# Multi-stage transformer with gated linear, latent, mixed and cross attention

A Trainium2 kernel in Tile, and a series of changes to it. Each change is traced through the code, then its result is given.

The kernel runs a sequence of stages over a 512-token stream and a 256-token context: a gated linear attention stage, latent attention with eight heads, mixer and cross-attention stages, feed-forward stages and a final stage. Most projections go through `dense`, where `weights` produces hi and lo F32R parts and `mm3` adds three products into a PSUM tile that the scalar and vector engines read out. The stages use pools whose tags hold a fixed number of slots, and `Tags.tile` picks the tag from the tile's name when that name is listed. Python generators such as `project`, `finish`, `probs` and `values` are interleaved by `zipgen`, which fixes the code order of the heads' work. The framework derives the semaphores from tile accesses, and a slot passes to the next tile of its tag once every access to the old one has finished.

## The inputs

The reference program's inputs, by name, type and shape:

~~~text
x: float32 [1, 512, 1024]
c: float32 [1, 1024]
ctx: float32 [1, 256, 1024]
c_ctx: float32 [1024]
w_ada: float32 [2, 1024, 6144]
b_ada: float32 [2, 6144]
norm_mix: float32 [2, 1024]
norm_ffn: float32 [2, 1024]
gla_w_in: float32 [1, 1024, 3072]
gla_gate_w1: float32 [1, 2, 1024, 16]
gla_gate_w2: float32 [1, 2, 16, 512]
gla_gate_b: float32 [1, 2, 512]
gla_out_norm: float32 [1, 256]
gla_w_out: float32 [1, 1024, 1024]
mla_w_down: float32 [1, 1024, 704]
mla_q_lora_norm: float32 [1, 384]
mla_kv_lora_norm: float32 [1, 256]
mla_w_uq: float32 [1, 384, 1536]
mla_w_ukv: float32 [1, 256, 2048]
mla_q_norm: float32 [1, 192]
mla_k_norm: float32 [1, 192]
mla_w_out: float32 [1, 1024, 1024]
ffn_w_up: float32 [2, 1024, 5632]
ffn_conv_w: float32 [2, 3, 5632]
ffn_conv_b: float32 [2, 5632]
ffn_w_down: float32 [2, 2816, 1024]
mem_2: float32 [1, 256, 1024]
norm_mix_2: float32 [2, 1024]
w_in_2: float32 [2, 1024, 8004]
rel_bias_a_2: float32 [2, 8, 320]
lambda_vecs_2: float32 [2, 4, 64]
subln_b_2: float32 [2, 128]
w_up_a_2: float32 [2, 512, 1024]
w_up_b_2: float32 [2, 512, 1024]
w_up_c_2: float32 [2, 512, 1024]
w_out_2: float32 [2, 1024, 1024]
norm_cross_2: float32 [2, 1024]
w_q_x_2: float32 [2, 1024, 256]
w_kv_x_2: float32 [2, 1024, 512]
w_o_x_2: float32 [2, 256, 1024]
norm_ffn_2: float32 [2, 1024]
w_gu_2: float32 [2, 1024, 5632]
w_down_2: float32 [2, 2816, 1024]
mem_norm_2: float32 [1024]
final_norm_2: float32 [1024]
~~~

## The kernel

This version passes the check below. Parts that the changes do not touch are left out, as marked.

~~~python
import math
from contextlib import ExitStack, contextmanager
import numpy as np
import concourse.bass as bass
import concourse.bacc as bacc
import concourse.tile as tile
from concourse import mybir
from concourse.bass_utils import run_bass_kernel_spmd
F32 = mybir.dt.float32
F32R = mybir.dt.float32r
I32 = mybir.dt.int32
BF16 = mybir.dt.bfloat16
AF = mybir.ActivationFunctionType
ALU = mybir.AluOpType
AX = mybir.AxisListType
PSUM = bass.MemoryType.PSUM
P = 128
D = 1024
KC = 8
TX = 512
TC = 256
TT = TX + TC
EPS = 1e-6
NEG = -1e30
VEC_COLS = {}
# ... lines 26 to 28 left out
    def add(name, m):
        nonlocal n
        cols[name] = n
        n += m
# ... lines 33 to 57 left out
VC, NVEC = _vec_layout()
C_ID, C_SEL, C_CORN, C_MASK, NCONST = 0, 128, 136, 264, 268
PE_PERM = np.array([a * 32 + h * 16 + f for h in range(2) for a in range(2) for f in range(16)])
# ... lines 61 to 110 left out
def _tm(w, nc):
    w = np.asarray(w)
    k, c = w.shape
    m = 1024 // nc
    a = w.reshape(k // 128 // m, m, 128, c // nc, nc).transpose(3, 0, 2, 1, 4)
    return np.ascontiguousarray(a.reshape(c // nc, k // 128 // m, 128, 1024))
def _colT(x, t):
    return np.ascontiguousarray(np.asarray(x).reshape(t, KC, 128).transpose(2, 1, 0).reshape(128, KC * t))
FFG = (8, 7, 7)
GATE_TAG = "d"
GATE_OFF = 0
WOZ, WOS = 2, (0, 0)
FG = 0
DONE_OFF = 0
SMALL = dict(v=(16, 4), y=(16, 6), t=(16, 4), el=(12, 4), fq=(12, 4), fk=(12, 4), m8=(8, 4), nm=(1, 12), sm=(1, 24),
             r=(1, 12), mx=(1, 12))
CM = (2, 3, 3, 0)
PM = dict(c=22, y=8, xh=16, xl="xh", vph=4, vpl="vph", sg=8, mk1=1, mk2=1, mk3=1, bias=4, bs=1, C_=1, S_=1)
PF = dict(c=48, xh=16, xl="xh")
ADA_OFF = 2000
def prep(i):
    i = {k: np.asarray(v) for k, v in i.items()}
    A = {}
# ... lines 134 to 139 left out
    A["cond"] = cond.reshape(P, KC * 32)
    A["consts"], A["rope"], A["axial"], A["glac"] = _consts()
    vec = np.zeros((P, NVEC), np.float32)
    def put(name, v):
        v = np.asarray(v).reshape(-1, P).T
        vec[:, VC[name]:VC[name] + v.shape[1]] = v
# ... lines 146 to 230 left out
class Tags:
    def __init__(self, pool, bufs):
        self.pool, self.bufs = pool, bufs
    def tile(self, shape, dt, name, tag):
        tag = name if name in self.bufs else tag
        if isinstance(self.bufs[tag], str):
            tag = self.bufs[tag]
        return self.pool.tile(shape, dt, name=name, tag=tag, bufs=self.bufs[tag])
class Kern:
    def __init__(self, ctx, tc, A):
        self.tc, self.nc, self.A = tc, tc.nc, A
        nc = self.nc
        self.const = ctx.enter_context(tc.tile_pool(name="const", bufs=1))
        self.wp = ctx.enter_context(tc.tile_pool(name="wp", bufs=1))
        self.sm = ctx.enter_context(tc.tile_pool(name="sm", bufs=1))
        self.xp = ctx.enter_context(tc.tile_pool(name="xp", bufs=8))
        self.dram = ctx.enter_context(tc.tile_pool(name="scr", bufs=1, space=bass.MemoryType.DRAM))
        c = self.const
        self.mem = []
        raw = c.tile([P, KC * 32], F32, name="condr")
        nc.sync.dma_start(raw, A["cond"])
        self.cond = c.tile([P, KC, 32], F32, name="cond")
        nc.scalar.activation(self.cond.rearrange("p a b -> p (a b)"), raw, AF.Silu)
        self.cst = c.tile([P, NCONST], F32, name="cst")
        nc.scalar.dma_start(self.cst, A["consts"])
        self.vec = c.tile([P, NVEC], F32, name="vec")
# ... lines 257 to 259 left out
        self.ones = c.tile([P, 128], F32, name="ones")
        nc.vector.memset(self.ones, 1.0)
        self.onesr = c.tile([P, 128], F32R, name="onesr")
        nc.vector.tensor_copy(self.onesr, self.ones)
        self.cornb = c.tile([P, 128], BF16, name="cornb")
        nc.vector.tensor_copy(self.cornb, self.cst[:, C_CORN:C_CORN + 128])
        self.oneb = c.tile([P, 64], BF16, name="oneb")
        nc.vector.memset(self.oneb, 1.0)
        self.ada = c.tile([P, 2, 48, 2], F32, name="ada")
        self.x = None
        self.acc = [None, None]
        self.done = []
    @contextmanager
    def low(self, off):
        p = self.tc.cur_priority
        self.tc.cur_priority = p + off
        yield
        self.tc.cur_priority = p
    @contextmanager
    def at(self, prio):
        p = self.tc.cur_priority
        self.tc.cur_priority = prio
        yield
        self.tc.cur_priority = p
    def v(self, name, j=0, n=1):
        o = VC[name] + j
        return self.vec[:, o:o + n]
    def small(self, n, name="small"):
        w, bufs = SMALL.get(name, (4, 8))
        return self.sm.tile([P, w], F32, name=name, tag=name, bufs=bufs)[:, :n]
    def xt(self, name="x", dt=F32):
        return self.xp.tile([P, TX], dt, name=name, tag="x")
    def load_x(self, src=None, eng=None):
        self.x = []
        for j in range(8):
            t = self.xt()
            ap = self.A["xT"][:, j * TX:(j + 1) * TX] if src is None else src[j]
            (eng or self.nc.scalar).dma_start(t, ap)
            self.x.append(t)
    def spill_x(self, name):
        out = []
        for j in range(8):
            d = self.dram.tile([P, TX], F32, name=f"{name}{j}", tag=f"{name}{j}")
            self.nc.scalar.dma_start(d, self.x[j])
            out.append(d)
        return out
    def load_w(self, ap, n=1024):
        raw = self.wp.tile([P, 1024], F32, name="wraw", tag="wraw", bufs=5)
        self.nc.sync.dma_start(raw[:, :n], ap)
        return raw
    def weights(self, ap, n):
        nc = self.nc
        raw = self.load_w(ap, n)
        out = []
        for j in range(0, n, 512):
            m = min(512, n - j)
            hi = self.wp.tile([P, 512], F32R, name="whi", tag="whi", bufs=5)
            lo = self.wp.tile([P, 512], F32R, name="wlo", tag="wlo", bufs=5)
# ... lines 318 to 321 left out
    def wfm(self, ap, nk):
        w = self.weights(ap, nk * 128)
        return [tuple(t[:, (k % 4) * 128:(k % 4) * 128 + 128] for t in w[k // 4]) for k in range(nk)]
    def wtm(self, aps):
        out = []
        for ap in aps:
            for hi, lo in self.weights(ap, 1024):
                for z in range(2):
                    out.append((hi[:, z * 256:z * 256 + 256], lo[:, z * 256:z * 256 + 256]))
        return out
    def mm3(self, ps, l, r, first, last):
        mm = self.nc.tensor.matmul
        mm(ps, l[0], r[0], start=first, stop=False)
        mm(ps, l[0], r[1], start=False, stop=False)
        mm(ps, l[1], r[0], start=False, stop=last)
    def dense(self, ap, nk, groups, pool, tag="d"):
        w = self.wfm(ap, nk)
        out = []
        for rhs, T in groups:
            ps = pool.tile([P, 512], F32, name="ps_d", tag=tag)
            out.append(ps[:, :T])
        for k in range(nk):
            for (rhs, T), ps in zip(groups, out):
                self.mm3(ps, w[k], rhs[k], k == 0, k == nk - 1)
        return out
    def split_to(self, hi, lo, src):
        self.nc.scalar.activation(hi, src, AF.Copy)
        self.nc.vector.tensor_tensor(lo, src, hi, op=ALU.subtract)
    def rsq(self, accs, n, pool, tag="b", var=False, eps=None):
        nc = self.nc
        st = pool.tile([P, 512], F32, name="st", tag=tag)
        offs, m = [], 0
        for acc, T in accs:
            offs.append((m, m + T // 128))
            for i in range(T // 128):
                nc.tensor.matmul(st[:, m:m + 1], acc[:, i * 128:i * 128 + 128], self.ones[:, :1], start=True,
                                 stop=True)
                m += 1
        v = self.small(m, "v")
        if eps is None:
            nc.vector.tensor_scalar(v, st[:, :m], 1.0 / n, EPS, op0=ALU.mult, op1=ALU.add)
        else:
            nc.vector.scalar_tensor_tensor(v, st[:, :m], 1.0 / n, eps, op0=ALU.mult, op1=ALU.add)
        y = self.small(m, "y")
        nc.vector.tensor_scalar(y.bitcast(I32), v.bitcast(I32), -0.5, float(0x5f375a86), op0=ALU.mult, op1=ALU.add)
        t = self.small(m, "t")
        nc.vector.tensor_tensor(t, y, y, op=ALU.mult)
        nc.vector.tensor_tensor(t, t, v, op=ALU.mult)
        nc.vector.scalar_tensor_tensor(t, t, -10.0 / 3, t, op0=ALU.add, op1=ALU.mult)
        y2 = self.small(m, "y")
        nc.vector.scalar_tensor_tensor(y2, t, 5.0, y, op0=ALU.add, op1=ALU.mult)
        t = self.small(m, "t")
        nc.vector.scalar_tensor_tensor(t, y2, -0.5 * 0.375 ** 3, y2, op0=ALU.mult, op1=ALU.mult)
        nc.vector.tensor_tensor(t, t, v, op=ALU.mult)
        y = self.small(m, "y")
        nc.vector.scalar_tensor_tensor(y, t, 1.5 * 0.375, y2, op0=ALU.add, op1=ALU.mult)
        if var:
            return [(y[:, a:b], v[:, a:b]) for a, b in offs]
        return [y[:, a:b] for a, b in offs]
    def bcast(self, r, T, tmp, pool, tag="b"):
        nc = self.nc
        nt = T // 128
        rh = self.sm.tile([P, 4], F32R, name="rh", tag="rh", bufs=6)[:, :nt]
        rl = self.small(nt, "rl")
        nc.vector.tensor_copy(rh, r)
        nc.vector.tensor_tensor(rl, r, rh.bitcast(F32), op=ALU.subtract)
        bc = pool.tile([P, 512], F32, name="bc", tag=tag)
        for z, (eng, part) in enumerate(((nc.vector, rh.bitcast(F32)), (nc.gpsimd, rl))):
            dg = tmp(T).bitcast(F32R)
            eng.tensor_tensor(dg.rearrange("p (a b) -> p a b", b=128),
                              self.id[:, None, :].to_broadcast([P, nt, 128]),
                              part[:, :, None].to_broadcast([P, nt, 128]), op=ALU.mult)
            nc.tensor.matmul(bc[:, :T], self.onesr, dg, start=z == 0, stop=z == 1)
        return bc[:, :T]
    def bcast_sb(self, r, T, tmp, pool, scale=1.0, tag="b"):
        b = self.bcast(r, T, tmp, pool, tag)
        s = tmp(T)
        self.nc.scalar.activation(s, b, AF.Copy, scale=scale)
        return s
    def sumsq(self, srcs, T, tmp):
        acc = None
        for s in srcs:
            acc = self.sq_add(acc, s, T, tmp)
        return acc
    def total(self, c, s, T, tmp):
        if c == 0:
            self.done.append(self.tc.cur_priority)
        if self.acc[c] is None:
            self.acc[c] = self.sm.tile([P, T], F32, name=f"acc{c}", tag=f"acc{c}", bufs=1)
            self.nc.scalar.activation(self.acc[c], s, AF.Square)
        else:
            q = tmp(T)
            self.nc.scalar.activation(q, s, AF.Square)
            self.nc.vector.tensor_tensor(self.acc[c], self.acc[c], q, op=ALU.add)
    def take(self, c, srcs, T, tmp):
        acc, self.acc[c] = self.acc[c], None
        return self.sumsq(srcs, T, tmp) if acc is None else acc
    def sq_add(self, acc, s, T, tmp):
        q = tmp(T)
        self.nc.scalar.activation(q, s, AF.Square)
        if acc is None:
            return q
        a = tmp(T)
        self.nc.vector.tensor_tensor(a, acc, q, op=ALU.add)
        return a
def ada_group(K, l, n, off=0):
    nc = K.nc
    ps = K.psa.tile([P, 512], F32, name="ada_ps", tag="a")
    for z in range(4):
        raw = K.load_w(K.A["w_ada"][(l * 12 + n) * 4 + z])
        with K.low(off):
            for k in range(2):
                for g in range(4):
                    nc.tensor.matmul(ps[32 * g:32 * g + 32, :128], K.cond[:, 2 * z + k, :],
                                     raw[:, k * 512 + g * 128:k * 512 + g * 128 + 128], start=z + k == 0,
                                     stop=z + k == 4, tile_position=(0, 32 * g))
        yield
    ev = K.sm.tile([P, 128], F32, name="ada_ev", tag="ada_ev", bufs=2)
    nc.vector.tensor_copy(ev, ps[:, :128])
    pt = K.psa.tile([P, 512], F32, name="ada_pt", tag="a")
    nc.tensor.matmul(pt[:, :8], ev, K.sel, start=True, stop=True)
    nc.vector.tensor_tensor(K.ada[:, l, 4 * n:4 * n + 4, :], pt[:, :8].rearrange("p (g i) -> p g i", i=2),
                            K.v(f"b_ada{l}", 4 * n, 4)[:, :, None].to_broadcast([P, 4, 2]), op=ALU.add)
    yield
def steps(gen, n):
    for _ in range(n):
        if next(gen, gen) is gen:
            return
def drain(gen):
    for _ in gen:
        pass
def norm_mod(K, l, which, norm, items, pool, tmp):
    nc = K.nc
    o = 24 if which else 0
    K.done = []
    rs = K.rsq([(K.take(c, srcs, T, tmp), T) for c, T, srcs, _ in items], D, pool)
    bcs = [K.bcast(r, T, tmp, pool) for r, (_, T, _, _) in zip(rs, items)]
    gain = K.const.tile([P, 8, 2], F32, name=f"mg{l}{which}")
    for z in (0, 4):
        nc.vector.scalar_tensor_tensor(gain[:, z:z + 4, :], K.ada[:, l, o + 8 + z:o + 12 + z, :], 1.0,
                                       K.v(norm, z, 4)[:, :, None].to_broadcast([P, 4, 2]), op0=ALU.add, op1=ALU.mult)
    for j in range(8):
        for (c, T, srcs, dst), bc in zip(items, bcs):
            t = tmp(T)
            nc.vector.scalar_tensor_tensor(t, srcs[j], gain[:, j, c:c + 1], bc, op0=ALU.mult, op1=ALU.mult)
            hi, lo = dst[j]
            sh = K.ada[:, l, o + j:o + j + 1, c]
            nc.scalar.activation(hi, t, AF.Identity, bias=sh)
            if j % 2:
                nc.scalar.activation(t, t, AF.Identity, bias=sh)
                nc.gpsimd.tensor_tensor(lo, t, hi, op=ALU.subtract)
            else:
                nc.vector.scalar_tensor_tensor(lo, t, sh, hi.bitcast(F32), op0=ALU.add, op1=ALU.subtract)
def norm_late(K, name, T, dst, pool, tmp):
    nc = K.nc
    acc = K.take(0, K.x, T, tmp)
    done, K.done = K.done, []
    for j, s in enumerate(K.x):
        hi, lo = dst[j]
        with K.at(done[j] + DONE_OFF if done else K.tc.cur_priority):
            nc.scalar.activation(hi, s, AF.Copy, scale=K.v(name, j))
            nc.vector.scalar_tensor_tensor(lo, s, K.v(name, j), hi.bitcast(F32), op0=ALU.mult, op1=ALU.subtract)
    return K.rsq([(acc, T)], D, pool)[0]
def mem_norm(K, pp, ps):
    nc, A = K.nc, K.A
    def tmp(T):
        return pp.tile([P, TT], F32, name="tmp", tag="c")[:, :T]
    ms = []
    for j in range(4):
        t = tmp(512)
        nc.scalar.dma_start(t, A["memT"][:, j * 512:j * 512 + 512])
        ms.append(t)
    acc = K.sumsq([t[:, z * TC:z * TC + TC] for t in ms for z in range(2)], TC, tmp)
    r, = K.rsq([(acc, TC)], D, ps)
    bc = K.bcast(r, TC, tmp, ps)
    K.mem = []
    for j in range(4):
        for z in range(2):
            m = ms[j][:, z * TC:z * TC + TC]
            nc.vector.scalar_tensor_tensor(m, m, K.v("mem_norm", 2 * j + z), bc, op0=ALU.mult, op1=ALU.mult)
        d = K.dram.tile([P, 512], F32, name=f"mem{j}", tag=f"mem{j}")
        nc.scalar.dma_start(d, ms[j])
        K.mem.append(d)
def gla_stage(K, l, pp, psx, psum, ps, cx, filler):
    nc, A = K.nc, K.A
    mm = nc.tensor.matmul
    def c3(name="c3", dt=F32):
        return pp.tile([P, TT], dt, name=name, tag="c")
    def tmp(T):
        return c3("tmp")[:, :T]
    gl = pp.tile([P, TT + 192], F32, name="glac", tag="gl")
    nc.scalar.dma_start(gl, A["glac"])
    RST = gl[:, :TT]
# ... lines 515 to 518 left out
    norm_mod(K, l, 0, f"norm_mix{l}", [(0, TX, K.x, gx[0]), (1, TC, cx, gc[0])], ps, tmp)
    def stack(dst, src, m):
        h = tmp(src.shape[-1])
        nc.scalar.activation(dst, src, AF.Copy)
        nc.vector.tensor_scalar(h, dst.bitcast(F32), K.cst[:, C_MASK + 2 * m + 1:C_MASK + 2 * m + 2], None, op0=ALU.mult)
        nc.vector.scalar_tensor_tensor(dst, src, K.cst[:, C_MASK + 2 * m:C_MASK + 2 * m + 1], h, op0=ALU.mult,
                                       op1=ALU.add)
    Z = c3("Z", F32R)
    for p, o, T in zip(K.dense(A["gla_w1"][0], 8, [gx, gc], ps), (0, TX), (TX, TC)):
        stack(Z[:, o:o + T], p, 0)
    W = c3("W", F32R)[:, :512]
    stack(W, K.load_w(A["gla_w2"], 512)[:, :512], 1)
    onx = [K.xt("onx") for _ in range(8)]
    onc = [pp.tile([P, TC], F32, name="onc", tag="cx") for _ in range(8)]
    st = {}
    def gates(h):
        st[h] = {}
        ms = []
        for d in range(2):
            m, e = c3("m"), c3("e")
            for o, T in ((0, TX), (TX, TC)):
                pz = ps.tile([P, 512], F32, name="pz", tag="d")[:, :T]
# ... lines 541 to 561 left out
    def decays(h):
        q, k = st[h]["qk"]
        st[h]["dirs"] = []
        for d in range(2):
# ... lines 566 to 582 left out
            el2 = K.sm.tile([P, 8], F32, name="el2", tag="el2", bufs=4)[:, :6]
# ... lines 584 to 603 left out
    def values(h):
        vt = [pp.tile([P, 3, 256], F32, name="vt", tag="c") for _ in range(2)]
        st[h]["v"] = [vt[tt // 3][:, tt % 3, :] for tt in range(6)]
        wv = K.wtm([A["gla_v"][2 * h + q2] for q2 in range(2)])
        for tt in (4, 5, 0, 1, 2, 3):
            pv = ps.tile([P, 512], F32, name="pv", tag="d")
            for kc in range(8):
                K.mm3(pv[:, :256], (hh[kc][:, tt * 128:tt * 128 + 128], hl[kc][:, tt * 128:tt * 128 + 128]), wv[kc],
                      kc == 0, kc == 7)
            nc.scalar.activation(st[h]["v"][tt], pv[:, :256], AF.Copy)
            yield
    def turn(h):
        for dd in st[h]["dirs"]:
            ks2 = dd[4]
            kst = pp.tile([P, 6, 128], F32, name="kst", tag="c")
            for p0, np_ in ((4, 2), (0, 4)):
                pt = ps.tile([P, 512], F32, name="pkt", tag="m")
# ... lines 621 to 633 left out
    def scores(h):
        dirs, vtok = st[h]["dirs"], st[h]["v"]
        (qdf, _, kif, ksf, _, _), (qdb, _, kib, ksb, _, _) = dirs
        ox = [ps.tile([P, 512], F32, name="ox", tag="o") for _ in range(2)]
        oc = ps.tile([P, 512], F32, name="oc", tag="o")
        st[h]["o"] = ox, oc
        def oreg(half, p):
            if p < 4:
                return ox[half][:, p * 128:p * 128 + 128]
            return oc[:, half * 256 + (p - 4) * 128:half * 256 + (p - 4) * 128 + 128]
        st[h]["oreg"] = oreg
        for p in (4, 5, 0, 1, 2, 3):
            f = slice(p * 128, p * 128 + 64)
            s = slice(p * 128 + 64, p * 128 + 128)
            X = ps.tile([P, 512], F32, name="X", tag="m")
# ... lines 649 to 654 left out
            sc = pp.tile([P, 192], F32, name="sc", tag="sc")
# ... lines 656 to 662 left out
    def chain(h):
        dirs, vtok, oreg = st[h]["dirs"], st[h]["v"], st[h]["oreg"]
        seqs = ([4, 5, 0, 1, 2, 3], [5, 4, 3, 2, 1, 0])
        S = [None, None]
        for i in range(6):
            for d in range(2):
# ... lines 669 to 674 left out
                if i < 5:
                    pS = ps.tile([P, 512], F32, name="pS", tag="m")[:, :256]
                    mm(pS, kst[:, p, :], vtok[p], start=True, stop=True)
                    Sn = pp.tile([P, 256], F32, name="S", tag="S")
# ... lines 679 to 738 left out
    for j in range(8):
        t = pp.tile([P, TC], F32, name="cx", tag="cx")
# ... lines 741 to 748 left out
def ffn_stage(K, l, pp, ps, cx):
    nc, A = K.nc, K.A
    W = TT if cx is not None else TX
    def ct(name, dt=F32):
        return pp.tile([P, W], dt, name=name, tag="c")
    def tmp(T):
        return ct("tmp")[:, :T]
# ... lines 756 to 780 left out
    for g, G in enumerate(FFG):
# ... lines 782 to 796 left out
        for n in range(8):
            out = K.dense(A[f"ff_dn{l}_{g}"][n], G, ag, ps)
            for c, (p, dst) in enumerate(zip(out, (K.x, cx))):
                nc.vector.scalar_tensor_tensor(dst[n], p, K.ada[:, l, 40 + n:41 + n, c], dst[n], op0=ALU.mult,
                                               op1=ALU.add)
                if g == 2:
                    K.total(c, dst[n], (TX, TC)[c], tmp)
def rope(K, src, C, S, tmp):
    nc = K.nc
    sw = tmp(TX)
    for a, b in ((0, 32), (32, 0), (64, 96), (96, 64)):
        nc.scalar.activation(sw[a:a + 32], src[b:b + 32], AF.Copy)
    t = tmp(TX)
    nc.vector.tensor_tensor(t, src, C, op=ALU.mult)
    nc.gpsimd.tensor_tensor(sw, sw, S, op=ALU.mult)
    r = tmp(TX)
    nc.vector.tensor_tensor(r, t, sw, op=ALU.add)
    return r
def mla_stage(K, l, pp, psx, psum, ps, cxd):
    nc, A = K.nc, K.A
    mm = nc.tensor.matmul
    def t2(name, dt=F32):
        return pp.tile([P, TX], dt, name=name, tag="c")
    def t3(name, dt=F32):
        return pp.tile([P, TT], dt, name=name, tag="k")
    def tmp(T):
        return t2("tmp")[:, :T]
    ax = pp.tile([P, 2 * TX], F32, name="axial", tag="ax")
    nc.scalar.dma_start(ax, A["axial"])
    C_, S_ = ax[:, :TX], ax[:, TX:]
    cx = []
    for j in range(4):
        t = t2("cx")
        for z in range(2):
            nc.scalar.dma_start(t[:, z * TC:z * TC + TC], cxd[2 * j + z])
            cx.append(t[:, z * TC:z * TC + TC])
    hx = [tuple(t2("hx" if j < 6 else "hx2", F32R) for _ in range(2)) for j in range(8)]
    hc = []
    for j in range(8):
        t = t2("hc", F32R)
        hc.append((t[:, :TC], t[:, TC:]))
    norm_mod(K, l, 0, f"norm_mix{l}", [(0, TX, K.x, hx), (1, TC, cx, hc)], ps, tmp)
    xd = K.spill_x("xsp")
    gx, gc = (hx, TX), (hc, TC)
    def evac(p, T, name="tmp"):
        t = t2(name)[:, :T]
        nc.scalar.activation(t, p, AF.Copy)
        return t
    def evac2(p, g, hi, lo):
        nc.scalar.activation(hi, p, AF.Copy, scale=g)
        nc.vector.scalar_tensor_tensor(lo, p, g, hi.bitcast(F32), op0=ALU.mult, op1=ALU.subtract)
    ckvh = [(t3("ckh", F32R), t3("ckl", F32R)) for _ in range(2)]
    cq = [(K.xt("cqh", F32R), K.xt("cql", F32R)) for _ in range(3)]
    sk, skc, sq0 = None, None, None
    for j in range(2):
        px, pc = K.dense(A["mla_dn"][3 + j], 8, [gx, gc], ps)
        g = K.v("kv_lora", j)
        evac2(px, g, ckvh[j][0][:, :TX], ckvh[j][1][:, :TX])
        evac2(pc, g, ckvh[j][0][:, TX:], ckvh[j][1][:, TX:])
        sk = K.sq_add(sk, px, TX, tmp)
        skc = K.sq_add(skc, pc, TC, tmp)
    (rkx, vkx), (rkc, vkc) = K.rsq([(sk, TX), (skc, TC)], 256, ps, var=True)
    rv = K.sm.tile([P, 6], F32, name="rv", tag="rv", bufs=1)
    nc.vector.tensor_copy(rv[:, :4], rkx)
    nc.vector.tensor_copy(rv[:, 4:], rkc)
    ev = K.sm.tile([P, 14], F32, name="ev", tag="ev", bufs=1)
    nc.vector.tensor_scalar(ev[:, :4], vkx, EPS, None, op0=ALU.mult)
    nc.vector.tensor_scalar(ev[:, 4:6], vkc, EPS, None, op0=ALU.mult)
    px, pc = K.dense(A["mla_dpe"][0], 8, [gx, gc], ps)
    sp = [(K.sumsq([px], TX, tmp), TX), (K.sumsq([pc], TC, tmp), TC)]
    gC, gS = t2("gC"), t2("gS")
    def tables(n):
        nc.vector.tensor_scalar(gC, C_, K.v(n), None, op0=ALU.mult)
        nc.vector.tensor_scalar(gS, S_, K.v(n + "s"), None, op0=ALU.mult)
    tables("kpe")
    rp = [rope(K, px, gC, gS, tmp), tmp(TC)]
    nc.scalar.activation(rp[1], pc, AF.Copy, scale=K.v("kpe"))
    for j in range(3):
        p, = K.dense(A["mla_dn"][j], 8, [gx], ps)
        evac2(p, K.v("q_lora", j), *cq[j])
        sq0 = K.sq_add(sq0, p, TX, tmp)
    r1, r2 = K.rsq(sp, 128, ps)
    tables("qpe")
    kp = t3("kp", F32R)
    for off, T, raw, r in ((0, TX, rp[0], r1), (TX, TC, rp[1], r2)):
        bc = K.bcast(r, T, tmp, ps)
        t = tmp(T)
        nc.vector.tensor_tensor(t, raw, bc, op=ALU.mult)
        dst = kp[:, off:off + T]
        nc.scalar.activation(dst, t, AF.Copy)
        nc.vector.tensor_tensor(dst[64:128], t[64:128], dst[64:128], op=ALU.subtract)
    st = ps.tile([P, 512], F32, name="st", tag="b")
    for i in range(4):
        mm(st[:, i:i + 1], sq0[:, i * 128:i * 128 + 128], K.ones[:, :1], start=True, stop=True)
# ... lines 891 to 893 left out
    ckc = ([(a[:, TX:], b[:, TX:]) for a, b in ckvh], TC)
    scale = 192 ** -0.5
    V, rk, pr, og = {}, {}, {}, []
    def vpair(b, off=0):
        w = K.weights(A["mla_uv"][b // 2], 1024)
        c = slice((b % 2) * 256, (b % 2) * 256 + 256)
        V[b] = []
        for tt in range(6):
            pv = ps.tile([P, 512], F32, name="pv", tag="d")[:, :256]
            with K.low(off):
                for kc in range(2):
                    K.mm3(pv, (ckvh[kc][0][:, tt * 128:tt * 128 + 128], ckvh[kc][1][:, tt * 128:tt * 128 + 128]),
                          (w[kc][0][:, c], w[kc][1][:, c]), kc == 0, kc == 1)
            t = t2("v", F32R)
            evac2(pv, rv[:, tt:tt + 1], t[:, :256], t[:, 256:])
            V[b].append(t)
    def project(h):
        px, pc = K.dense(A["mla_uk"][h], 2, [ckx, ckc], ps)
        kr, kcr = evac(px, TX, "kr"), evac(pc, TC, "kr")
        sq = []
        for raw, T in ((kr, TX), (kcr, TC)):
            q = tmp(T)
            nc.gpsimd.tensor_tensor(q, raw, raw, op=ALU.mult)
            sq.append((q, T))
        yield
        p, = K.dense(A["mla_uq"][h], 3, [(cq, TX)], ps)
        qn = (t2("qnh", F32R), t2("qnl", F32R))
        nc.scalar.activation(qn[0], p, AF.Copy, scale=K.v("qn"))
        nc.vector.scalar_tensor_tensor(qn[1], p, K.v("qn"), qn[0].bitcast(F32), op0=ALU.mult, op1=ALU.subtract)
        sq.append((K.sumsq([p], TX, tmp), TX))
        yield
        p, = K.dense(A["mla_uqpe"][h], 3, [(cq, TX)], ps)
        sq.append((K.sumsq([p], TX, tmp), TX))
        qpr = rope(K, p, gC, gS, tmp)
        yield
        (r1, _), (r2, _), (rq, vq), (rp, _) = K.rsq(sq, 128, ps, var=True, eps=ev)
        ratio = K.small(4, "ratio")
        nc.vector.tensor_tensor(ratio, vq, rq, op=ALU.mult)
        nc.vector.tensor_tensor(ratio, ratio, rp, op=ALU.mult)
        sc = K.sm.tile([P, 8], F32, name="qsc", tag="qsc", bufs=4)
        nc.vector.tensor_scalar(sc[:, :4], rq, scale, None, op0=ALU.mult)
        nc.vector.tensor_scalar(sc[:, 4:], rq, -scale, None, op0=ALU.mult)
        rk[h] = kr, kcr, qpr, qn, sc, r1, r2, ratio
        yield
    def finish(h):
        kr, kcr, qpr, qn, sc, r1, r2, ratio = rk.pop(h)
        kn = (t3("knh", F32R), t3("knl", F32R))
        qp = (t2("qph", F32R), t2("qpl", F32R))
        for r, T, raw, g, dst in ((ratio, TX, qpr, 1.0, qp),
                                  (r1, TX, kr, K.v("kn"), (kn[0][:, :TX], kn[1][:, :TX])),
                                  (r2, TC, kcr, K.v("kn"), (kn[0][:, TX:], kn[1][:, TX:]))):
            bc = K.bcast(r, T, tmp, ps)
            t = tmp(T)
            nc.vector.scalar_tensor_tensor(t, raw, g, bc, op0=ALU.mult, op1=ALU.mult)
            nc.scalar.activation(dst[0], t, AF.Copy)
            eng = nc.gpsimd if any(raw is z for z in (kr, kcr, qpr)[:FG]) else nc.vector
            eng.tensor_tensor(dst[1], t, dst[0], op=ALU.subtract)
            yield
        pr[h] = kn, qn, qp, sc
    def probs(h, Pm):
        kn, qn, qp, sc = pr[h]
        for t in range(4):
            q = slice(t * 128, t * 128 + 128)
            S = ps.tile([P, 1024], F32, name="S", tag="S")
            for ks in (slice(0, 512), slice(512, 768)):
                K.mm3(S[:, ks], (qn[0][:, q], qn[1][:, q]), (kn[0][:, ks], kn[1][:, ks]), True, False)
                mm(S[:, ks], qp[0][:, q], kp[:, ks], start=False, stop=False)
                mm(S[:, ks], qp[1][:, q], kp[:, ks], start=False, stop=True)
            nm = K.small(1, "nm")
            nc.vector.tensor_reduce(nm, S[:, :TT], axis=AX.X, op=ALU.max)
            nc.vector.tensor_tensor(nm, nm, sc[:, 4 + t:5 + t], op=ALU.mult)
            p = t3("P")
            sm = K.small(1, "sm")
            nc.scalar.activation(p, S[:, :TT], AF.Exp, scale=sc[:, t:t + 1], bias=nm, accum_out=sm)
            nc.vector.reciprocal(sm, sm)
            nc.gpsimd.tensor_scalar(p, p, sm, 1.0, op0=ALU.mult, op1=ALU.mult)
            Pm.append(p)
            yield
    def values(h, Pm):
        po = ps.tile([P, 512], F32, name="po", tag="o")
        c = (h % 2) * 128
        for kc in range(6):
            pt = ps.tile([P, 512], F32, name="pt", tag="m")
            for t in range(4):
                nc.tensor.transpose(pt[:, t * 128:t * 128 + 128], Pm[t][:, kc * 128:kc * 128 + 128], K.id)
            ph, pl = t2("vph", F32R), t2("vpl", F32R)
            K.split_to(ph, pl, pt)
            v = V[h // 2][kc]
            K.mm3(po, (v[:, c:c + 128], v[:, 256 + c:384 + c]), (ph, pl), kc == 0, kc == 5)
            yield
        og.append(evac(po, TX, "og"))
    oo = []
    def ps_split(n=8):
        for t in og[len(oo):n]:
            hi, lo = t2("oh", F32R), t2("ol", F32R)
            K.split_to(hi, lo, t)
            oo.append((hi, lo))
    def wo(z):
        for j in range(8):
            px, = K.dense(A["mla_wo"][j][:, z * 512:z * 512 + 512], 4, [(oo[4 * z:4 * z + 4], TX)], ps)
            nc.vector.scalar_tensor_tensor(K.x[j], px, K.ada[:, l, 16 + j:17 + j, 0], K.x[j], op0=ALU.mult,
                                           op1=ALU.add)
            if z:
                K.total(0, K.x[j], TX, tmp)
            yield
    drain(project(0))
    drain(finish(0))
    drain(project(1))
    vpair(0)
    psx.close()
    ps = psum(psx, "ps1", d=2, m=2, S=1, o=1, b=1)
    prev = iter(())
    for h in range(8):
        if h % 2 == 0 and h:
            vpair(h // 2)
        Pm = []
        fin = finish(h + 1) if h < 7 else iter(())
        pj = project(h + 2) if h < 6 else iter(())
        for z, _ in enumerate(zipgen(zipgen(fin, probs(h, Pm)), zipgen(prev, pj))):
            if h == 6 and z == WOZ:
                ps_split(4)
                K.load_x(xd)
                w0 = wo(0)
            if h > 6 or h == 6 and z > WOZ:
                steps(w0, WOS[h - 6])
        prev = values(h, Pm)
    for _ in prev:
        steps(w0, 1)
    drain(w0)
    psx.close()
    ps = psum(psx, "ps1b", d=6, b=2)
    ps_split()
    drain(wo(1))
def attn_out(K, Pm, nk, V, ps, t2, res, causal=True):
    nc = K.nc
    po = ps.tile([P, 512], F32, name="po", tag="o")
    res.append(po)
    for kc in range(nk):
        q0 = kc if causal else 0
        n = (4 - q0) * 128
        pt = ps.tile([P, 512], F32, name="pt", tag="m")
        for t in range(q0, 4):
            nc.tensor.transpose(pt[:, (t - q0) * 128:(t - q0) * 128 + 128], Pm[t][:, kc * 128:kc * 128 + 128], K.id)
        ph, pl = t2("vph", F32R)[:, :n], t2("vpl", F32R)[:, :n]
        K.split_to(ph, pl, pt[:, :n])
        v = V(kc)
        if isinstance(v, tuple):
            K.mm3(po[:, q0 * 128:], v, (ph, pl), kc == 0, kc == nk - 1)
        else:
            last = kc == nk - 1
            if last:
                nc.tensor.matmul(po[0:64, q0 * 128:], v[:, 0:64], pl, start=False, stop=False)
            nc.tensor.matmul(po[:, q0 * 128:], v, ph, start=kc == 0, stop=last)
            if not last:
                nc.tensor.matmul(po[0:64, q0 * 128:], v[:, 0:64], pl, start=False, stop=False)
        yield
# ... lines 1050 to 1057 left out
def stack_v(K, pv, out, r=None):
# ... lines 1059 to 1064 left out
    else:
        nc.scalar.activation(w[:, :, 0], p3, AF.Copy, scale=r)
        nc.vector.scalar_tensor_tensor(w[:, :, 1], p3, r, w[:, :, 0].bitcast(F32), op0=ALU.mult, op1=ALU.subtract)
def zipgen(a, b):
    while True:
        x = next(a, a)
        y = next(b, b)
        if x is a and y is b:
            return
        yield
def mixer2_stage(K, l, pp, ps, mem):
    nc, A = K.nc, K.A
    mm = nc.tensor.matmul
    def t2(name, dt=F32):
        return pp.tile([P, TX], dt, name=name, tag="c")
    def tmp(T, name="tmp"):
        return t2(name)[:, :T]
# ... lines 1082 to 1084 left out
    bs, C_, S_ = (pp.tile([P, TX], F32, name=n, tag=n) for n in ("bs", "C_", "S_"))
# ... lines 1086 to 1089 left out
    rtok = K.sm.tile([P, 4], F32, name="rtok", tag="rtok", bufs=2)
    nc.vector.tensor_copy(rtok, rt_)
    xd = K.spill_x(f"xm{l}_")
    gx = (xn, TX)
    def proj(name, n, rot=True, scale=1.0):
        p, = K.dense(A[f"b{l}_{name}"][n], 8, [gx], ps)
        hi, lo = t2("ph", F32R), t2("pl", F32R)
# ... lines 1097 to 1104 left out
    def half(pair, e, c=slice(None)):
        r = slice(64 * e, 64 * e + 64)
        return pair[0][r, c], pair[1][r, c]
    def vproj(name, stacked):
        out = [(K.xt("vh", F32R), K.xt("vl", F32R)) for _ in range(4)]
        for b in range(2):
            w = K.wtm([A[f"b{l}_{name}"][2 * b + q] for q in range(2)])
            c = slice(b * 256, b * 256 + 256)
            for tt in range(4):
                pv = ps.tile([P, 512], F32, name="pv", tag="d")[:, :256]
# ... lines 1115 to 1128 left out
    def gates(i):
        for j in range(8):
            w = K.wfm(A[f"b{l}_gt"][8 * i + j], 8)
            pg = ps.tile([P, 512], F32, name="pg", tag=GATE_TAG)
# ... lines 1133 to 1135 left out
            sgs[j] = y[j] if i == 0 else pp.tile([P, TX], F32, name="sg", tag="sg")
# ... lines 1137 to 1167 left out
    wst = ps.tile([P, 512], F32, name="wst", tag="m")
    for t in range(4):
        nc.tensor.transpose(wst[:, t * 64:t * 64 + 64], kw[64:128, t * 128:t * 128 + 128], K.id[64:128, 64:128])
    wi = K.sm.tile([P, 4, 4], F32, name="wi", tag="wi", bufs=2)
# ... lines 1172 to 1176 left out
    def selection():
        for t in (3, 2, 1):
# ... lines 1179 to 1181 left out
            for h in range(4):
                pl = ps.tile([P, 512], F32, name="pl", tag="m")[:, :n]
# ... lines 1184 to 1200 left out
            mk = pp.tile([P, 128 * (t + 1)], F32, name="mk", tag=f"mk{t}")
# ... lines 1202 to 1221 left out
    def scores(qp, kp, e, t, corner):
        n = 128 * (t + 1)
        S = ps.tile([P, 512], F32, name="S", tag="s")[:, :n]
# ... lines 1225 to 1227 left out
        return S, n
    def probs64(qp, kp, add, Pm):
        Pm += [[], []]
        for t in range(4):
# ... lines 1232 to 1238 left out
    def values64(Pm, V, j, o):
        return attn_pair(K, Pm, 4, lambda kc, e: V[kc][j // 2][:, (j % 2) * 256 + e * 128:(j % 2) * 256 + e * 128 + 128],
                         ps, t2, o)
    def probsB(qp, kp, Pm):
        Pm.append([])
        for t in range(4):
# ... lines 1245 to 1271 left out
    def pairs(n):
        return [t2("o") for _ in range(n)]
    lam_init = 0.8 - 0.6 * math.exp(-0.3 * l)
    lam = K.sm.tile([P, 1], F32, name="lam", tag="lam", bufs=2)
# ... lines 1276 to 1294 left out
    def probs(b, j, Pm):
        if b == 0:
            bt = [pp.tile([P, 512], F32, name="bias", tag="bias") for _ in range(2)]
            for e in range(2):
                nc.scalar.dma_start(bt[e], A[f"b{l}_bias"][2 * j + e])
                nc.gpsimd.memset(bt[e][0:64, 448:512], NEG)
            return probs64(*qk[b, j], lambda t, e: bt[e][:, 384 - 128 * t:512], Pm)
        if b == 1:
            return probsB(*qk[b, j], Pm)
        return probs64(*qk[b, j], lambda t, e: masks[t], Pm)
    def values(b, j, Pm):
        return (valuesB if b == 1 else values64)(Pm, V[b], j, o[b][j])
# ... lines 1307 to 1343 left out
def cross_mem(K, l, t2, ps, out):
# ... lines 1345 to 1362 left out
    for n in range(2):
        p = ps.tile([P, 512], F32, name="pvx", tag="d")[:, :256]
# ... lines 1365 to 1372 left out
def cross2_stage(K, l, pp, ps, mem):
    nc, A = K.nc, K.A
    def t2(name, dt=F32):
        return pp.tile([P, TX], dt, name=name, tag="c")
    def tmp(T, name="tmp"):
        return t2(name)[:, :T]
# ... lines 1379 to 1393 left out
    def probs(j, Pm):
        Pm += [[], []]
        for t in range(4):
            q = slice(t * 128, t * 128 + 128)
            for e in range(2):
                r = slice(64 * e, 64 * e + 64)
                S = ps.tile([P, 512], F32, name="S", tag="s")[:, :TC]
                K.mm3(S, (qps[j][0][r, q], qps[j][1][r, q]), (kk[j][0][r], kk[j][1][r]), True, True)
                nm = K.small(1, "nm")
                nc.vector.tensor_reduce(nm, S, axis=AX.X, op=ALU.max, negate=True)
                nc.vector.tensor_scalar(nm, nm, 0.125, None, op0=ALU.mult)
                p = tmp(TC, "p")
                sm = K.small(1, "sm")
                nc.scalar.activation(p, S, AF.Exp, scale=0.125, bias=nm, accum_out=sm)
                nc.vector.reciprocal(sm, sm)
                nc.gpsimd.tensor_scalar(p, p, sm, 1.0, op0=ALU.mult, op1=ALU.mult)
                Pm[e].append(p)
                yield
    def values(j, Pm):
        o = t2("o")
        yield from attn_pair(K, Pm, 2, lambda kc, e: vv[kc][:, j * 256 + e * 128:j * 256 + e * 128 + 128], ps, t2, o,
                             causal=False)
        K.split_to(oX[j][0], oX[j][1], o)
# ... lines 1417 to 1426 left out
def ffn2_stage(K, l, pp, ps):
    nc, A = K.nc, K.A
    def t2(name, dt=F32):
        return pp.tile([P, TX], dt, name=name, tag="c")
    def tmp(T):
        return t2("tmp")[:, :T]
# ... lines 1433 to 1457 left out
def final_stage(K, out, pp, ps):
    nc = K.nc
    def tmp(T):
        return pp.tile([P, TX], F32, name="tmp", tag="c")[:, :T]
# ... lines 1462 to 1467 left out
ALL = ("mem", "gla", "ffn0", "mla", "ffn1", "mix0", "cross0", "sw0", "mix1", "cross1", "sw1", "final")
def build(tc, A, outs, stages=ALL):
    nc = tc.nc
    def has(*s):
        return any(z in stages for z in s)
    def psum(stack, name, **bufs):
        return Tags(stack.enter_context(tc.tile_pool(name=name, bufs=1, space=PSUM, reuse_waits="tile")), bufs)
    with ExitStack() as ctx:
        K = Kern(ctx, tc, A)
# ... lines 1477 to 1479 left out
        if has("mem", "gla", "ffn0", "cross0", "cross1"):
            with tc.tile_pool(name="p0", bufs=1, reuse_waits="tile") as pp:
# ... lines 1482 to 1485 left out
                def load_cx():
                    for j in range(8):
                        t = pp.tile([P, TC], F32, name="cx", tag="cx")
                        nc.sync.dma_start(t, cxd[j])
                        cx.append(t)
                def adag(groups, off):
                    for l, n in groups:
                        yield from ada_group(K, l, n, off)
                rest = [(0, n) for n in range(4, 12)] + [(1, n) for n in range(12)]
                if has("gla"):
# ... lines 1496 to 1502 left out
                    cx = gla_stage(K, 0, pp, psx, psum, ps, cx, lambda n: steps(ag, n))
                else:
                    load_cx()
                    if has("mem", "cross0", "cross1"):
                        mem_norm(K, pp, ps)
                    ag = adag([(0, n) for n in range(12)] + rest[8:], 0)
                if has("ffn0"):
                    drain(ag)
                    psx.close()
                    ps = psum(psx, "ps0f", d=6, b=2)
                    ffn_stage(K, 0, pp, ps, cx)
                cxd = []
                for j in range(8):
                    d = K.dram.tile([P, TC], F32, name=f"cxd{j}", tag=f"cxd{j}")
                    nc.scalar.dma_start(d, cx[j])
                    cxd.append(d)
                if "cx" in outs:
                    for j in range(8):
                        nc.sync.dma_start(outs["cx"][:, j * TC:(j + 1) * TC], cx[j])
                psx.close()
        if has("mla"):
            with tc.tile_pool(name="p1", bufs=1, reuse_waits="tile") as pp, ExitStack() as psx:
                pp = Tags(pp, dict(c=28, kr=4, vph=4, vpl="vph", P=9, k=9, ax=1))
                ps = K.psa = psum(psx, "ps1a", d=5, b=2, a=1)
                if not has("ffn0"):
                    for n in range(12):
                        drain(ada_group(K, 1, n))
                mla_stage(K, 1, pp, psx, psum, ps, cxd)
        def pool(stack, name, bufs):
            return Tags(stack.enter_context(tc.tile_pool(name=name, bufs=1, reuse_waits="tile")), bufs)
        if has("ffn1"):
            with ExitStack() as psx:
                pp = pool(psx, "p1f", PF)
                ps = K.psa = psum(psx, "ps1f", d=5, b=2, a=1)
                if not has("mla"):
                    for n in range(12):
                        drain(ada_group(K, 1, n))
                ffn_stage(K, 1, pp, ps, None)
        for l in range(2):
            with ExitStack() as psx:
                pp = pool(psx, f"p2{l}", PM)
                mem = []
                ps = psum(psx, f"ps2{l}", d=3, m=2, s=2, o=1, b="m")
                if has(f"mix{l}"):
                    mixer2_stage(K, l, pp, ps, mem)
                if has(f"cross{l}"):
                    cross2_stage(K, l, pp, ps, mem)
            with ExitStack() as psx:
                pp = pool(psx, f"p2f{l}", PF)
                ps = psum(psx, f"ps2f{l}", d=6, b=2)
                if has(f"sw{l}"):
                    ffn2_stage(K, l, pp, ps)
                if l == 1 and has("final"):
                    final_stage(K, outs["out"], pp, ps)
        if not has("final"):
            for j in range(8):
                nc.sync.dma_start(outs["out"][:, j * TX:(j + 1) * TX], K.x[j])
def kernel(**inputs):
    arrays = prep(inputs)
    nc = bacc.Bacc("TRN2", target_bir_lowering=False, num_devices=1)
    A = {n: nc.dram_tensor(n, a.shape, mybir.dt.from_np(a.dtype), kind="ExternalInput").ap() for n, a in arrays.items()}
    out = nc.dram_tensor("out", (P, KC * TX), F32, kind="ExternalOutput").ap()
    with tile.TileContext(nc, schedule_with_timeline_sim=True) as tc:
        build(tc, A, {"out": out})
    r = run_bass_kernel_spmd(nc, [arrays], core_ids=[0])
    o = np.asarray(r.results[0]["out"]).reshape(P, KC, TX)
    return np.ascontiguousarray(o.transpose(2, 1, 0).reshape(1, TX, D))
~~~

## The check

Each version is built for the chip and then run in the instruction-level simulator with its race detector on. The run must end, and the outputs must be finite and agree with the reference within bounds. A version can fail by a data race (a PSUM bank conflict among them), a semaphore race, a deadlock, NaN or inf, wrong values, a read of memory that it has not written, or a refusal by the build. The simulator fills memory that was never written with NaN and refuses most reads of bytes that still belong to an earlier tile. Tile gives a tile its slot at its first write; tiles of one tag take their slots in the order in which the code first writes them, while other ready work may be reordered; a deadlock over slots is found when the kernel is built.

## Change 1, to the kernel above

~~~diff
--- before.py
+++ after.py
@@ -119,6 +119,15 @@
 FFG = (8, 7, 7)
 GATE_TAG = "d"
 GATE_OFF = 0
+VP = (0, 0)
+def PRO(project, finish, vpair, keype):
+    kp = keype()
+    drain(project(0))
+    steps(kp, 1)
+    drain(finish(0))
+    drain(kp)
+    drain(project(1))
+    vpair(0)
 WOZ, WOS = 2, (0, 0)
 FG = 0
 DONE_OFF = 0
@@ -364,17 +373,13 @@
             nc.vector.scalar_tensor_tensor(v, st[:, :m], 1.0 / n, eps, op0=ALU.mult, op1=ALU.add)
         y = self.small(m, "y")
         nc.vector.tensor_scalar(y.bitcast(I32), v.bitcast(I32), -0.5, float(0x5f375a86), op0=ALU.mult, op1=ALU.add)
-        t = self.small(m, "t")
-        nc.vector.tensor_tensor(t, y, y, op=ALU.mult)
-        nc.vector.tensor_tensor(t, t, v, op=ALU.mult)
-        nc.vector.scalar_tensor_tensor(t, t, -10.0 / 3, t, op0=ALU.add, op1=ALU.mult)
-        y2 = self.small(m, "y")
-        nc.vector.scalar_tensor_tensor(y2, t, 5.0, y, op0=ALU.add, op1=ALU.mult)
-        t = self.small(m, "t")
-        nc.vector.scalar_tensor_tensor(t, y2, -0.5 * 0.375 ** 3, y2, op0=ALU.mult, op1=ALU.mult)
-        nc.vector.tensor_tensor(t, t, v, op=ALU.mult)
-        y = self.small(m, "y")
-        nc.vector.scalar_tensor_tensor(y, t, 1.5 * 0.375, y2, op0=ALU.add, op1=ALU.mult)
+        for _ in range(3):
+            t = self.small(m, "t")
+            nc.vector.scalar_tensor_tensor(t, y, -0.5, y, op0=ALU.mult, op1=ALU.mult)
+            nc.vector.tensor_tensor(t, t, v, op=ALU.mult)
+            y2 = self.small(m, "y")
+            nc.vector.scalar_tensor_tensor(y2, t, 1.5, y, op0=ALU.add, op1=ALU.mult)
+            y = y2
         if var:
             return [(y[:, a:b], v[:, a:b]) for a, b in offs]
         return [y[:, a:b] for a, b in offs]
@@ -862,29 +867,33 @@
     ev = K.sm.tile([P, 14], F32, name="ev", tag="ev", bufs=1)
     nc.vector.tensor_scalar(ev[:, :4], vkx, EPS, None, op0=ALU.mult)
     nc.vector.tensor_scalar(ev[:, 4:6], vkc, EPS, None, op0=ALU.mult)
-    px, pc = K.dense(A["mla_dpe"][0], 8, [gx, gc], ps)
-    sp = [(K.sumsq([px], TX, tmp), TX), (K.sumsq([pc], TC, tmp), TC)]
     gC, gS = t2("gC"), t2("gS")
-    def tables(n):
+    kp = t3("kp", F32R)
+    def tables(n, gC, gS):
         nc.vector.tensor_scalar(gC, C_, K.v(n), None, op0=ALU.mult)
         nc.vector.tensor_scalar(gS, S_, K.v(n + "s"), None, op0=ALU.mult)
-    tables("kpe")
-    rp = [rope(K, px, gC, gS, tmp), tmp(TC)]
-    nc.scalar.activation(rp[1], pc, AF.Copy, scale=K.v("kpe"))
+    def keype():
+        px, pc = K.dense(A["mla_dpe"][0], 8, [gx, gc], ps)
+        sp = [(K.sumsq([px], TX, tmp), TX), (K.sumsq([pc], TC, tmp), TC)]
+        kC, kS = t2("kC"), t2("kS")
+        tables("kpe", kC, kS)
+        rp = [rope(K, px, kC, kS, tmp), tmp(TC)]
+        nc.scalar.activation(rp[1], pc, AF.Copy, scale=K.v("kpe"))
+        yield
+        r1, r2 = K.rsq(sp, 128, ps)
+        for off, T, raw, r in ((0, TX, rp[0], r1), (TX, TC, rp[1], r2)):
+            bc = K.bcast(r, T, tmp, ps)
+            t = tmp(T)
+            nc.vector.tensor_tensor(t, raw, bc, op=ALU.mult)
+            dst = kp[:, off:off + T]
+            nc.scalar.activation(dst, t, AF.Copy)
+            nc.vector.tensor_tensor(dst[64:128], t[64:128], dst[64:128], op=ALU.subtract)
+        yield
+    tables("qpe", gC, gS)
     for j in range(3):
         p, = K.dense(A["mla_dn"][j], 8, [gx], ps)
         evac2(p, K.v("q_lora", j), *cq[j])
         sq0 = K.sq_add(sq0, p, TX, tmp)
-    r1, r2 = K.rsq(sp, 128, ps)
-    tables("qpe")
-    kp = t3("kp", F32R)
-    for off, T, raw, r in ((0, TX, rp[0], r1), (TX, TC, rp[1], r2)):
-        bc = K.bcast(r, T, tmp, ps)
-        t = tmp(T)
-        nc.vector.tensor_tensor(t, raw, bc, op=ALU.mult)
-        dst = kp[:, off:off + T]
-        nc.scalar.activation(dst, t, AF.Copy)
-        nc.vector.tensor_tensor(dst[64:128], t[64:128], dst[64:128], op=ALU.subtract)
     st = ps.tile([P, 512], F32, name="st", tag="b")
     for i in range(4):
         mm(st[:, i:i + 1], sq0[:, i * 128:i * 128 + 128], K.ones[:, :1], start=True, stop=True)
@@ -996,16 +1005,13 @@
             if z:
                 K.total(0, K.x[j], TX, tmp)
             yield
-    drain(project(0))
-    drain(finish(0))
-    drain(project(1))
-    vpair(0)
     psx.close()
     ps = psum(psx, "ps1", d=2, m=2, S=1, o=1, b=1)
+    PRO(project, finish, vpair, keype)
     prev = iter(())
     for h in range(8):
-        if h % 2 == 0 and h:
-            vpair(h // 2)
+        if h % 2 == VP[0] and h // 2 + VP[1] < 4 and h + VP[1]:
+            vpair(h // 2 + VP[1])
         Pm = []
         fin = finish(h + 1) if h < 7 else iter(())
         pj = project(h + 2) if h < 6 else iter(())
@@ -1522,7 +1528,7 @@
                 psx.close()
         if has("mla"):
             with tc.tile_pool(name="p1", bufs=1, reuse_waits="tile") as pp, ExitStack() as psx:
-                pp = Tags(pp, dict(c=28, kr=4, vph=4, vpl="vph", P=9, k=9, ax=1))
+                pp = Tags(pp, dict(c=18, v=12, hx="v", hx2="kr", kr=4, vph=4, vpl="vph", P=8, k=9, ax=1))
                 ps = K.psa = psum(psx, "ps1a", d=5, b=2, a=1)
                 if not has("ffn0"):
                     for n in range(12):
@@ -1562,7 +1568,7 @@
     nc = bacc.Bacc("TRN2", target_bir_lowering=False, num_devices=1)
     A = {n: nc.dram_tensor(n, a.shape, mybir.dt.from_np(a.dtype), kind="ExternalInput").ap() for n, a in arrays.items()}
     out = nc.dram_tensor("out", (P, KC * TX), F32, kind="ExternalOutput").ap()
-    with tile.TileContext(nc, schedule_with_timeline_sim=True) as tc:
+    with tile.TileContext(nc) as tc:
         build(tc, A, {"out": out})
     r = run_bass_kernel_spmd(nc, [arrays], core_ids=[0])
     o = np.asarray(r.results[0]["out"]).reshape(P, KC, TX)
~~~

The change moves the `kpe` work into a generator run by `PRO` after `project(0)`, retags `hx`/`hx2` onto `v`/`kr`, gives `rsq` three Newton steps, and drops timeline scheduling. Two things are to be checked: whether all reads of `hx2`, `keype`'s included, can finish before `project(0)` needs the `kr` slots, and whether six `y` slots cover the results `rsq` keeps live.

`Tags.tile` resolves `hx2` to `kr`, so the hi and lo tiles of `hx[6]` and `hx[7]` take all four `kr` slots. Every `dense` over `gx` reads them, and the last to be reached is `K.dense(A["mla_dpe"][0], 8, [gx, gc], ps)` inside `keype`. `kp = keype()` runs none of that body; `steps(kp, 1)` enters it only after `drain(project(0))`.

In `project(0)` the `mla_uk` tiles `px` and `pc` fill both slots of `d=2` in `ps1`. Their only readers are the two `evac` calls named `"kr"`, which need `kr` slots. The tiles of `mla_uq` and `mla_uqpe` come next in tag `d`, and `keype`'s two stand fifth and sixth. So `kr` waits for the `mla_dpe` reads, those wait for `d`, and `d` waits for `kr`.

Each `rsq` call writes four `y` tiles, two live at a time along the chain. `rk` keeps one result until `finish`, which makes three of six, so `y` is no obstacle. The circle through `kr` and `d` cannot be scheduled.

Verdict: it deadlocks.

Result: the version deadlocked.

~~~text
DeadlockException: Deadlock detected!
Tile x_13104 (needed by I-13105, InstDMACopy from kernel.py::306) is waiting for a slot of tag 'x' (without tag= or offset=, a tile's tag is its name) of pool 'xp' (bufs=8); all of that tag's slots are held by cqh_10092, cqh_10094, cqh_10096, cql_10093, cql_10095, cql_10097, x_13100, x_13102.
Tile kr_10427 (needed by I-10428, InstActivation from kernel.py::848) is waiting for a slot of tag 'kr' (without tag= or offset=, a tile's tag is its name) of pool 'p1' (bufs=4); all of that tag's slots are held by hx2_9937, hx2_9938, hx2_9939, hx2_9940.
Tile ps_d_10441 (needed by I-10442, InstMatmult from kernel.py::343) is waiting for a slot of tag 'd' of pool 'ps1' (bufs=2); all of that tag's slots are held by ps_d_10413, ps_d_10414.
[cut]
~~~

## Change 2, to the kernel above

~~~diff
--- before.py
+++ after.py
@@ -981,21 +981,13 @@
             v = V[h // 2][kc]
             K.mm3(po, (v[:, c:c + 128], v[:, 256 + c:384 + c]), (ph, pl), kc == 0, kc == 5)
             yield
-        og.append(evac(po, TX, "og"))
+        og.append(evac(po, TX))
     oo = []
-    def ps_split(n=8):
-        for t in og[len(oo):n]:
+    def ps_split():
+        for t in og[len(oo):]:
             hi, lo = t2("oh", F32R), t2("ol", F32R)
             K.split_to(hi, lo, t)
             oo.append((hi, lo))
-    def wo(z):
-        for j in range(8):
-            px, = K.dense(A["mla_wo"][j][:, z * 512:z * 512 + 512], 4, [(oo[4 * z:4 * z + 4], TX)], ps)
-            nc.vector.scalar_tensor_tensor(K.x[j], px, K.ada[:, l, 16 + j:17 + j, 0], K.x[j], op0=ALU.mult,
-                                           op1=ALU.add)
-            if z:
-                K.total(0, K.x[j], TX, tmp)
-            yield
     drain(project(0))
     drain(finish(0))
     drain(project(1))
@@ -1007,23 +999,21 @@
         if h % 2 == 0 and h:
             vpair(h // 2)
         Pm = []
+        if h == 7:
+            ps_split()
         fin = finish(h + 1) if h < 7 else iter(())
         pj = project(h + 2) if h < 6 else iter(())
-        for z, _ in enumerate(zipgen(zipgen(fin, probs(h, Pm)), zipgen(prev, pj))):
-            if h == 6 and z == WOZ:
-                ps_split(4)
-                K.load_x(xd)
-                w0 = wo(0)
-            if h > 6 or h == 6 and z > WOZ:
-                steps(w0, WOS[h - 6])
+        drain(zipgen(zipgen(fin, probs(h, Pm)), zipgen(prev, pj)))
         prev = values(h, Pm)
-    for _ in prev:
-        steps(w0, 1)
-    drain(w0)
+    K.load_x(xd)
+    drain(prev)
     psx.close()
     ps = psum(psx, "ps1b", d=6, b=2)
     ps_split()
-    drain(wo(1))
+    for j in range(8):
+        px, = K.dense(A["mla_wo"][j], 8, [(oo, TX)], ps)
+        nc.vector.scalar_tensor_tensor(K.x[j], px, K.ada[:, l, 16 + j:17 + j, 0], K.x[j], op0=ALU.mult, op1=ALU.add)
+        K.total(0, K.x[j], TX, tmp)
 def attn_out(K, Pm, nk, V, ps, t2, res, causal=True):
     nc = K.nc
     po = ps.tile([P, 512], F32, name="po", tag="o")
~~~

The change replaces the two-part `wo` generator, its first part interleaved with the last head's `values`, by one eight-block `dense` over `mla_wo` at the end, splitting finished heads at `h == 7`. Two things are to be checked: whether tag `c` has room for the early `oh`/`ol` tiles beside head 7's live tiles, and whether `oo` holds all eight heads in order when `dense` reads it.

At `h == 6` tag `c` holds twelve `v` tiles, five finished heads, four of head 6's `qn` and `qp`, and head 7's `qpr` and two `qn`: 24. `finish(7)` adds two `qp` and ends `qpr`, with one scratch tile beside them: 26 of 28. `gC` and `gS` ended with `project(7)` at `h == 5`.

At `h == 7` six `v` tiles, head 7's four and six finished heads make 16. `ps_split()` writes two tiles before each finished head is released, so its last split stands at 10 + 1 + 2 + 10 = 23. It leaves 22, and `values(6)` appends one more: 23. In this pool `probs(7)` and `values(6)` otherwise write tags `P` and `vph`, so `c` has room.

Each `values` generator is exhausted before the next is started, so `og` grows in head order. The first `ps_split()` takes `og[0:]`, six heads; after `drain(prev)` the second takes `og[6:]`, two. `oo` then has eight pairs, and `dense` multiplies `w[k]` by `oo[k]`, head k's block of `mla_wo`.

Verdict: it passes the check.

Result: the version passed the check.

## Change 3, to the kernel above

~~~diff
--- before.py
+++ after.py
@@ -119,6 +119,15 @@
 FFG = (8, 7, 7)
 GATE_TAG = "d"
 GATE_OFF = 0
+VP = (0, 0)
+def PRO(project, finish, vpair, keype):
+    kp = keype()
+    drain(project(0))
+    steps(kp, 1)
+    drain(finish(0))
+    drain(kp)
+    drain(project(1))
+    vpair(0)
 WOZ, WOS = 2, (0, 0)
 FG = 0
 DONE_OFF = 0
@@ -862,29 +871,33 @@
     ev = K.sm.tile([P, 14], F32, name="ev", tag="ev", bufs=1)
     nc.vector.tensor_scalar(ev[:, :4], vkx, EPS, None, op0=ALU.mult)
     nc.vector.tensor_scalar(ev[:, 4:6], vkc, EPS, None, op0=ALU.mult)
-    px, pc = K.dense(A["mla_dpe"][0], 8, [gx, gc], ps)
-    sp = [(K.sumsq([px], TX, tmp), TX), (K.sumsq([pc], TC, tmp), TC)]
     gC, gS = t2("gC"), t2("gS")
-    def tables(n):
+    kp = t3("kp", F32R)
+    def tables(n, gC, gS):
         nc.vector.tensor_scalar(gC, C_, K.v(n), None, op0=ALU.mult)
         nc.vector.tensor_scalar(gS, S_, K.v(n + "s"), None, op0=ALU.mult)
-    tables("kpe")
-    rp = [rope(K, px, gC, gS, tmp), tmp(TC)]
-    nc.scalar.activation(rp[1], pc, AF.Copy, scale=K.v("kpe"))
+    def keype():
+        px, pc = K.dense(A["mla_dpe"][0], 8, [gx, gc], ps)
+        sp = [(K.sumsq([px], TX, tmp), TX), (K.sumsq([pc], TC, tmp), TC)]
+        kC, kS = t2("kC"), t2("kS")
+        tables("kpe", kC, kS)
+        rp = [rope(K, px, kC, kS, tmp), tmp(TC)]
+        nc.scalar.activation(rp[1], pc, AF.Copy, scale=K.v("kpe"))
+        yield
+        r1, r2 = K.rsq(sp, 128, ps)
+        for off, T, raw, r in ((0, TX, rp[0], r1), (TX, TC, rp[1], r2)):
+            bc = K.bcast(r, T, tmp, ps)
+            t = tmp(T)
+            nc.vector.tensor_tensor(t, raw, bc, op=ALU.mult)
+            dst = kp[:, off:off + T]
+            nc.scalar.activation(dst, t, AF.Copy)
+            nc.vector.tensor_tensor(dst[64:128], t[64:128], dst[64:128], op=ALU.subtract)
+        yield
+    tables("qpe", gC, gS)
     for j in range(3):
         p, = K.dense(A["mla_dn"][j], 8, [gx], ps)
         evac2(p, K.v("q_lora", j), *cq[j])
         sq0 = K.sq_add(sq0, p, TX, tmp)
-    r1, r2 = K.rsq(sp, 128, ps)
-    tables("qpe")
-    kp = t3("kp", F32R)
-    for off, T, raw, r in ((0, TX, rp[0], r1), (TX, TC, rp[1], r2)):
-        bc = K.bcast(r, T, tmp, ps)
-        t = tmp(T)
-        nc.vector.tensor_tensor(t, raw, bc, op=ALU.mult)
-        dst = kp[:, off:off + T]
-        nc.scalar.activation(dst, t, AF.Copy)
-        nc.vector.tensor_tensor(dst[64:128], t[64:128], dst[64:128], op=ALU.subtract)
     st = ps.tile([P, 512], F32, name="st", tag="b")
     for i in range(4):
         mm(st[:, i:i + 1], sq0[:, i * 128:i * 128 + 128], K.ones[:, :1], start=True, stop=True)
@@ -996,16 +1009,13 @@
             if z:
                 K.total(0, K.x[j], TX, tmp)
             yield
-    drain(project(0))
-    drain(finish(0))
-    drain(project(1))
-    vpair(0)
     psx.close()
     ps = psum(psx, "ps1", d=2, m=2, S=1, o=1, b=1)
+    PRO(project, finish, vpair, keype)
     prev = iter(())
     for h in range(8):
-        if h % 2 == 0 and h:
-            vpair(h // 2)
+        if h % 2 == VP[0] and h // 2 + VP[1] < 4 and h + VP[1]:
+            vpair(h // 2 + VP[1])
         Pm = []
         fin = finish(h + 1) if h < 7 else iter(())
         pj = project(h + 2) if h < 6 else iter(())
@@ -1522,7 +1532,7 @@
                 psx.close()
         if has("mla"):
             with tc.tile_pool(name="p1", bufs=1, reuse_waits="tile") as pp, ExitStack() as psx:
-                pp = Tags(pp, dict(c=28, kr=4, vph=4, vpl="vph", P=9, k=9, ax=1))
+                pp = Tags(pp, dict(c=18, v=12, hx="v", hx2="kr", kr=4, vph=4, vpl="vph", P=8, k=9, ax=1))
                 ps = K.psa = psum(psx, "ps1a", d=5, b=2, a=1)
                 if not has("ffn0"):
                     for n in range(12):
@@ -1562,7 +1572,7 @@
     nc = bacc.Bacc("TRN2", target_bir_lowering=False, num_devices=1)
     A = {n: nc.dram_tensor(n, a.shape, mybir.dt.from_np(a.dtype), kind="ExternalInput").ap() for n, a in arrays.items()}
     out = nc.dram_tensor("out", (P, KC * TX), F32, kind="ExternalOutput").ap()
-    with tile.TileContext(nc, schedule_with_timeline_sim=True) as tc:
+    with tile.TileContext(nc) as tc:
         build(tc, A, {"out": out})
     r = run_bass_kernel_spmd(nc, [arrays], core_ids=[0])
     o = np.asarray(r.results[0]["out"]).reshape(P, KC, TX)
~~~

The change moves the `kpe` projection, rope and `kp` writes into a generator run by `PRO` inside pool `ps1`, retags `hx`/`hx2` onto `v`/`kr`, shrinks `c` and `P`, and drops timeline scheduling. Two things are to be checked: whether `keype`'s reads of `hx2` can finish before `project(0)` needs the `kr` slots, and whether 18 `c` slots cover `hc` and the other tiles live through `PRO`.

The dictionary entry `hx2="kr"` puts four tiles, hi and lo of `hx[6]` and `hx[7]`, in the four `kr` slots. Their final reader is the `mla_dpe` `dense` in `keype`, a body that first runs at `steps(kp, 1)`, after `drain(project(0))`. `PRO` is called after `ps` became `ps1`, where `d=2`.

`project(0)` first fills both `d` slots with the `mla_uk` results `px` and `pc`. `evac(px, TX, "kr")` and `evac(pc, TC, "kr")` are all that read them, and each must write a `kr` tile. No `kr` slot is free until `mla_dpe` has read `hx2`. The `mla_dpe` tiles follow those of `mla_uq` and `mla_uqpe` in tag `d`, so they need `px` and `pc` gone. Each of the two tags waits for the other.

At that point `c` holds eight `hc` tiles and `gC`, `gS`: 10 of 18. The further `c` tiles of `project(0)` depend on the blocked `evac` or on the next `d` tile, so `c` is not what stops the build; the `kr` and `d` circle is.

Verdict: it deadlocks.

Result: the version deadlocked.

~~~text
DeadlockException: Deadlock detected!
Tile x_13032 (needed by I-13033, InstDMACopy from kernel.py::306) is waiting for a slot of tag 'x' (without tag= or offset=, a tile's tag is its name) of pool 'xp' (bufs=8); all of that tag's slots are held by cqh_10060, cqh_10062, cqh_10064, cql_10061, cql_10063, cql_10065, x_13028, x_13030.
Tile kr_10391 (needed by I-10392, InstActivation from kernel.py::852) is waiting for a slot of tag 'kr' (without tag= or offset=, a tile's tag is its name) of pool 'p1' (bufs=4); all of that tag's slots are held by hx2_9909, hx2_9910, hx2_9911, hx2_9912.
Tile ps_d_10405 (needed by I-10406, InstMatmult from kernel.py::343) is waiting for a slot of tag 'd' of pool 'ps1' (bufs=2); all of that tag's slots are held by ps_d_10377, ps_d_10378.
[cut]
~~~
